# A change to a kernel

A Trainium2 kernel in raw Bass. Each change is traced through the code before it is run; then its result is given, and at the end why.

## The inputs

From the reference program:

~~~python
D_MODEL = 1024
BATCH = 1
SEQ = 256
DEPTH = 2
DEC_BATCH = 1
DEC_SEQ = 64
PAST_LEN = 256
CHUNK = 64
Q_BLOCK = 128
EPS = 1e-6
NEG_INF = -1e30
H_A = 4
DK_A = 32
DV_A = 64
GLA_RANK = 16
GLA_TAU = 16.0
H_D = 4
DK_D = 64
DV_D = 128
H_R = 4
DK_R = 64
DV_R = 64
ROPE_BASE = 10000.0
D_FF = 2816
W_GLA = H_A * DV_A
W_DIFF = H_D * DV_D
W_RET = H_R * DV_R
D_MIX = W_GLA + W_DIFF + W_RET
IN_SPLITS = (GLA_RANK, H_A * DK_A, H_A * DK_A, W_GLA, W_GLA,
             2 * H_D * DK_D, 2 * H_D * DK_D, W_DIFF,
             H_R * DK_R, H_R * DK_R, W_RET, W_RET)
D_IN = 3344
kernel_name = 'hymba_gla_diff_retention_macaron_step'
_drawn_inputs = setup_inputs
def setup_inputs(seed: int = 0) -> dict:
    key = jax.random.key(seed)
    ks = jax.random.split(key, 24)
    f32 = jnp.float32
    def nrm(k, shape, scale):
        return jax.random.normal(k, shape, f32) * scale
    def gain(k, shape):
        return 1.0 + 0.05 * jax.random.normal(k, shape, f32)
    return {
        'x_prompt': nrm(ks[0], (BATCH, SEQ, D_MODEL), 1.0),
        'x_sample': nrm(ks[1], (DEC_BATCH, DEC_SEQ, D_MODEL), 1.0),
        'cache_diff_k': nrm(ks[2], (DEPTH, DEC_BATCH, PAST_LEN, H_D, 2 * DK_D), 1.0),
        'cache_diff_v': nrm(ks[3], (DEPTH, DEC_BATCH, PAST_LEN, H_D, DV_D), 1.0),
        'state_gla': nrm(ks[4], (DEPTH, DEC_BATCH, H_A, DK_A, DV_A), 1.0),
        'state_ret': nrm(ks[5], (DEPTH, DEC_BATCH, H_R, DK_R, DV_R), 1.0),
        'ffn1_norm_pre': gain(ks[6], (DEPTH, D_MODEL)),
        'ffn1_w_up': nrm(ks[7], (DEPTH, D_MODEL, 2 * D_FF), D_MODEL ** -0.5),
        'ffn1_w_down': nrm(ks[8], (DEPTH, D_FF, D_MODEL), D_FF ** -0.5),
        'ffn1_norm_post': gain(ks[9], (DEPTH, D_MODEL)),
        'mix_norm_pre': gain(ks[10], (DEPTH, D_MODEL)),
        'w_in': nrm(ks[11], (DEPTH, D_MODEL, D_IN), D_MODEL ** -0.5),
        'w_gla_a2': nrm(ks[12], (DEPTH, GLA_RANK, H_A * DK_A), GLA_RANK ** -0.5),
        'b_gla_a': nrm(ks[13], (DEPTH, H_A * DK_A), 0.1),
        'gla_norm': gain(ks[14], (DEPTH, H_A, DV_A)),
        'diff_lambda': nrm(ks[15], (DEPTH, 4, DK_D), 0.1),
        'diff_subln': gain(ks[16], (DEPTH, DV_D)),
        'ret_norm': gain(ks[17], (DEPTH, H_R, DV_R)),
        'w_out': nrm(ks[18], (DEPTH, D_MIX, D_MODEL), D_MIX ** -0.5),
        'mix_norm_post': gain(ks[19], (DEPTH, D_MODEL)),
        'ffn2_norm_pre': gain(ks[20], (DEPTH, D_MODEL)),
        'ffn2_w_up': nrm(ks[21], (DEPTH, D_MODEL, 2 * D_FF), D_MODEL ** -0.5),
        'ffn2_w_down': nrm(ks[22], (DEPTH, D_FF, D_MODEL), D_FF ** -0.5),
        'ffn2_norm_post': gain(ks[23], (DEPTH, D_MODEL)),
    }
def setup_inputs(seed=0):
    import zlib
    import numpy as np
    out = dict(_drawn_inputs(seed))
    spreads = {}
    factors = {'diff_lambda': 3.473}
    for name, (base, spread) in spreads.items():
        noise = np.random.default_rng([zlib.crc32(name.encode()), seed]).standard_normal(out[name].shape)
        drawn = base * np.exp(spread * noise) if base else spread * noise
        out[name] = jnp.asarray(drawn.astype(out[name].dtype))
    for name, factor in factors.items():
        out[name] = (out[name] * factor).astype(out[name].dtype)
    return out
~~~

## The kernel

This version passes the check below. Parts that the changes do not touch are left out, as marked.

~~~python
from contextlib import ExitStack
import numpy as np
import concourse.bass as bass
from concourse import mybir
F32 = mybir.dt.float32
F32R = mybir.dt.float32r
U8 = mybir.dt.uint8
ACT = mybir.ActivationFunctionType
ALU = mybir.AluOpType
AX = mybir.AxisListType
P = 128
DEPTH, D, D_FF, D_IN = 2, 1024, 2816, 3344
T_P, T_S, PAST = 256, 64, 256
T = T_P + T_S
KD = D // P
KF = D_FF // P
TOK = (0, 128, 192)
EPS = 1e-6
RANK, H, DK_A, DV_A, DK_D, DV_D, DK_R, DV_R = 16, 4, 32, 64, 64, 128, 64, 64
# ... lines 20 to 23 left out
ROWS = ROW_B + 12
# ... lines 25 to 33 left out
G_F1, G_MIX = 0, KF + KD
G_OUT = G_MIX + N_MIX
G_F2 = G_OUT + N_OUT
# ... lines 37 to 43 stand in the diff
STAT_OF = {"b": 4, "c": 5}
STAT_BANK = {"b": 4, "c": 6}
LEVELS = (128, 64, 32, 16, 8, 4, 2, 1, 0)
SPLITS = DKK + DV + (GV, GV + 1, RV, RV + 1)
ATT = [(h, b) for h in range(H) for b in range(3)]
KEYS = (1, 2, 3)
# ... lines 50 to 52 left out
G_BANK = tuple(v if v < OPENING + 2 else (v - OPENING - 2) % 3 for v in range(N_MIX))
G_PRIOR = tuple(max([w for w in range(v) if G_BANK[w] == G_BANK[v]], default=None) for v in range(N_MIX))
def tile_steps(v, *cuts):
    at = (0,) + cuts + (KD,)
# ... lines 57 to 59 left out
    tile_steps(4, 6)[:1] + [("logit",)] + tile_steps(4, 6)[1:] + P8[5][:1] + [("decay",)] + P8[5][1:] + tile_steps(6) + [("past", 0), ("past", 1), ("rot", 0), ("weight", 0)]
# ... lines 61 to 93 left out
        elif kind in ("tok", "ret_kt"):
# ... lines 95 to 119 left out
        elif kind in ("gla_state", "ret_state"):
            pe.append(kind)
            dve.append(kind)
        elif kind in ("gla_o", "rot", "ret_s", "ret_o"):
# ... lines 124 to 162 left out
def constants():
    parts, at = [], {}
    def add(name, a):
        at[name] = (sum(x.shape[1] for x in parts), a.shape[1])
# ... lines 167 to 203 left out
    mean, pick = np.zeros((P, 8, 44)), np.zeros((P, 8, P))
    for q, (c, w) in ROW_AT.items():
        for h in range(w):
            rows = slice(h * P // w, (h + 1) * P // w)
# ... lines 208 to 221 left out
def build(nc, ins, outs, table_at):
    ctx = ExitStack()
    with ctx:
        def sb(name, shape, dt=F32):
            return ctx.enter_context(nc.sbuf_tensor(name, shape, dt))
        def sem(name):
            return ctx.enter_context(nc.semaphore(name))
# ... lines 229 to 236 left out
        N_PAR = 16 * 10
        NCONST -= 8 * P
        const = sb("const", [P, NCONST])
# ... lines 240 to 246 stand in the diff
        rs = sb("rs", [P, T])
        var = sb("var", [P, 4])
        inv = sb("inv", [P, 4])
        ssum = sb("ssum", [P, T])
# ... lines 251 to 254 left out
        def placer(start):
            here = [start]
            def place(name, shape, dt=F32):
                size = (1 if dt == U8 else 4) * int(np.prod(shape[1:]))
                t = nc.alloc_sbuf_tensor_at(name, shape, dt, offset=here[0])
                here[0] += (size + 31) // 32 * 32
                return t
            return place, here
        place, here = placer(base)
# ... lines 264 to 266 left out
        place, here = placer(region)
# ... lines 268 to 272 left out
        place, here = placer(region)
        x_in = place("x_in", [P, 3, D])
        par_in = place("par_in", [P, P])
        lam_in = place("lam_in", [P, DEPTH, 4, DK_D])
        lam_p = place("lam_p", [P, DEPTH * 2, DK_D])
        place, here = placer(region)
        z0 = here[0]
# ... lines 280 to 287 stand in the diff
        dv_tok = place("dv_tok", [P, 3, H, P])
        gv_tok = place("gv_tok", [P, 3, 256])
        gk_tok = place("gk_tok", [P, 3, P])
        scores = place("scores", [P, H, 4, P])
# ... lines 292 to 294 left out
        kc_t = place("kc_t", [P, H, PAST])
        vc = place("vc", [P, 2, H * P])
        decay = place("decay", [P, T])
        wgt_0 = place("wgt_0", [P, T])
        qk_0 = place("qk_0", [P, 2, T])
# ... lines 300 to 307 stand in the diff
        st_r = place("st_r", [P, 2, 2, DV_R])
# ... lines 309 to 316 stand in the diff
        ps_g, ps_m = ps[:, 0:4, :], ps[:, 4:8, :]
        ps_stat, ps_rs = ps[:, 6, :], ps[:, 7, :]
# ... lines 319 to 323 left out
        def C(name):
            a, n = table_at[name]
            return const[:, a:a + n]
        x_loaded = sem("x_loaded")
# ... lines 328 to 333 stand in the diff
        w_hi, w_lo, w_used = sem("w_hi"), sem("w_lo"), sem("w_used")
        evac = sem("evac")
        x_new = sem("x_new")
        y_norm = sem("y_norm")
        xn_hi, xn_lo = sem("xn_hi"), sem("xn_lo")
        sq_x = sem("sq_x")
        x_sum_hi, x_sum = sem("sum_of_last_squares"), sem("sum_of_squares_of_x")
        x_stat, x_root = sem("mean_square_of_x_replicated"), sem("root_of_mean_square_of_x")
        x_add = sem("x_add")
        ss_mm = sem("ss_mm")
        ss_sqrt = sem("ss_sqrt")
        inv_out = sem("inv_out")
        rs_mm = sem("rs_mm")
        up_mul, silu, prod = sem("gate_scaled"), sem("silu_done"), sem("hidden_product")
        hid_hi, hid_lo = sem("hid_hi"), sem("hid_lo")
        y_sq = sem("y_sq")
        y_acc = sem("y_acc")
        past_in = sem("past_in")
        kv_stored, st_stored = sem("keys_and_values_stored"), sem("states_stored")
        params = sem("params")
        y_stored = sem("y_stored")
        passed = sem("passed")
        x_turn, x_turned, y_turn = sem("x_turned_on_pe"), sem("x_turned_and_copied"), sem("y_turned_on_pe")
        y_rows, y_scaled, y_last = sem("y_rows"), sem("y_rows_scaled"), sem("y_last_rows")
        x_mm = sem("x_mm")
        mem_set = sem("scores_zeroed")
        lam_s = sem("lam_s")
        mix = {k: sem(f"mix_{k}") for k in ("pe", "act", "dve", "pool")}
        place_of = {k: {name: n + 1 for n, name in enumerate(v)} for k, v in MILESTONES.items()}
        reached = {"pe": 0, "act": 0, "dve": 0, "pool": 0}
        def mark(who, instruction, name):
            reached[who] = reached[who] % len(MILESTONES[who]) + 1
            assert place_of[who][name] == reached[who], (who, name, MILESTONES[who][reached[who] - 1])
            instruction.then_inc(mix[who], 1)
# ... lines 368 to 374 left out
        def _(sp):
            def load(l, u, s, src, k):
                sp.wait_ge(w_used, l * UNITS + u + 1)
                sp.dma_start(raw[s][:, 0:k * P].rearrange("p (k c) -> p k c", k=k), src).then_inc(raw_in[s], 16)
# ... lines 379 to 420 left out
        def hi(act, l, u, i=0):
            if u >= UNITS:
                l, u = l + 1, u - UNITS
            if l < DEPTH:
                s, cols = slot(l, u), blocks_of(u) * P
                act.wait_ge(raw_in[s], 16 * i + landed(l, u))
                act.activation(w_h[s][:, 0:cols], raw[s][:, 0:cols], ACT.Copy).then_inc(w_hi, 1)
# ... lines 428 to 435 left out
        def _(pool):
# ... lines 437 to 457 left out
            def qk(l, n):
                cols = slice(0, T_P if LEVELS[n] >= 64 else T)
                after(pool, l, "act", f"weight{n}")
                if n >= 2:
                    after(pool, l, "pe", f"level{n - 2}")
# ... lines 463 to 468 stand in the diff
                sum_x(l, 0)
                if l == 0:
                    for i in range(PIECES):
# ... lines 472 to 477 stand in the diff
                pool.wait_ge(w_used, SLOTS + l * UNITS + U_MIX)
                then_pass(pool)
                pool.dma_start(kc_raw, ins["cache_diff_k"][bass.ds(l, 1), 0].rearrange("a (i p) h d -> p (a i) (h d)", p=P)
# ... lines 481 to 492 stand in the diff
                    if kind == "decay":
                        dist(l, 0)
# ... lines 495 to 505 left out
                    elif kind == "gla_state":
                        after(pool, l, "dve", "gla_state")
                        then_pass(pool)
                        for i, name in enumerate(("prompt", "sample")):
                            pool.dma_start(outs[f"state_gla_{name}"][bass.ds(l, 1), 0].rearrange("a h d v -> (a h d) v"),
                                           st_a[:, i, :]).then_inc(st_stored, 16)
# ... lines 512 to 521 left out
                    elif kind == "ret_state":
                        after(pool, l, "dve", "ret_state")
                        then_pass(pool)
                        for i, name in enumerate(("prompt", "sample")):
                            pool.dma_start(outs[f"state_ret_{name}"][bass.ds(l, 1), 0].rearrange("a (j h) d v -> (a h d) j v", j=2),
                                           st_r[:, i, :, :]).then_inc(st_stored, 16)
# ... lines 528 to 538 left out
        def _(pe):
# ... lines 540 to 570 left out
            def stat_y(l, m):
                pe.wait_ge(y_acc, (l * 3 + m + 1) * (KD - 1) + 2)
                for i in range(3):
                    pe.matmul(ps_stat[:, i:i + 1], ssum[:, TOK[i]:TOK[i] + P], C("ones")[:, 0:1], start=i == 0, stop=False,
                              skip_group_check=True)
                pe.wait_ge(y_sq, (l * 3 + m + 1) * KD)
                for i in range(3):
                    mm = pe.matmul(ps_stat[:, i:i + 1], sq[1][:, TOK[i]:TOK[i] + P], C("ones")[:, 0:1], start=False, stop=True,
                                   skip_group_check=True)
# ... lines 580 to 589 left out
            def ffn(l, u0, g0, norm, n, m):
# ... lines 591 to 615 left out
                if last:
                    pe.wait_ge(evac, l * GROUPS + g0 + KF)
# ... lines 618 to 620 left out
                if last:
                    pe.wait_ge(evac, l * GROUPS + g0 + KF + KD - 1)
                    pe.wait_ge(x_turned, 6)
                    turned(y, Y_BANK, 0, KD - 1, y_turn)
                    pe.wait_ge(evac, l * GROUPS + g0 + KF + KD)
# ... lines 626 to 647 left out
            half_rows = lambda h: slice(64 * (h % 2), 64 * (h % 2) + 64)
            def heads_out(bank, j, sc, v_tok, s0, q0):
                pair = (2 * j, 2 * j + 1)
                out = lambda h: ps[half_rows(h), bank, :]
                v = lambda h, i: v_tok[:, i, h * 64:(h + 1) * 64]
                s = lambda h: sc[:, h, :, :].rearrange("p b c -> p (b c)")
                for h in pair:
                    pe.matmul(out(h)[:, 0:256], v(h, 0), s(h)[:, 256:512], start=True, stop=False, skip_group_check=True)
                for h in pair:
# ... lines 657 to 665 stand in the diff
                    who, name = READER[SHARED[i - 1][0]]
                    after(pe, l, who, f"{name}{SHARED[i - 1][1]}")
                else:
                    pe.wait_ge(evac, l * GROUPS + G_MIX + OPENING)
# ... lines 670 to 676 stand in the diff
                    mark("pe", mm, f"kct{n}")
                elif kind == "logit":
# ... lines 679 to 690 stand in the diff
                        after(pe, l, "pool", f"qk{n}")
                    if n:
                        after(pe, l, "dve", f"score{n - 1}")
# ... lines 694 to 702 left out
                    for tile, at, b in todo:
                        for h in range(H):
# ... lines 705 to 707 left out
                            else:
                                s0 = TOK[tile] + 64 * b
# ... lines 710 to 713 left out
                elif kind == "ketok":
                    after(pe, l, "dve", "k_end")
                    shared_free(l, kind)
                    for i in range(3):
                        mm = pe.transpose(bank3[:, i * P:(i + 1) * P], qk_w[0][:, 1, TOK[i]:TOK[i] + P], C("ident"))
                    mark("pe", mm, "ketok")
                elif kind == "gla_state":
                    after(pe, l, "act", "ketok")
# ... lines 722 to 733 stand in the diff
                        shared_free(l, kind, n)
                    else:
                        after(pe, l, "act", "abs")
                        after(pe, l, "dve", "minus")
                    mark("pe", pe.matmul(ps[:, ROT_BANK[n], 0:T], C("rot"), z[:, RQ + n, :], start=True, stop=True), f"rot{n}")
                elif kind == "ret_s":
# ... lines 740 to 743 left out
                    for at, w, si, ti, st in ((256, 256, 0, 0, True), (0, 128, P, P, False), (128, 128, TOK[2], TOK[2], False)):
                        for hh, bank in ((0, 3), (1, 7)):
                            r = half_rows(hh)
                            mm = pe.matmul(ps[:, bank, at:at + w], k[r, si:si + P], q[r, ti:ti + w], start=st, stop=at == 128,
                                           skip_group_check=True)
# ... lines 749 to 755 left out
                elif kind == "ret_state":
                    after(pe, l, "act", "ret_kt1")
                    after(pe, l, "act", "tok11")
                    shared_free(l, kind)
                    for j in range(2):
                        c = slice(j * P, (j + 1) * P)
# ... lines 762 to 775 stand in the diff
                    mark("pe", pe.matmul(bank3[:, 0:T], C("mean64"), y[:, 6 + n, :], start=True, stop=True), f"ret_mu{n}")
                elif kind == "att_s":
                    h, b = ATT[n]
# ... lines 779 to 795 stand in the diff
                    after(pe, l, *(("act", f"att_t{n - 1}") if n else ("dve", "gla_o1")))
                    for kt in range(KEYS[ATT[n][1]]):
                        p = probs[:, n % 2, kt * P:(kt + 1) * P]
# ... lines 799 to 814 left out
                elif kind == "stat":
# ... lines 816 to 822 left out
                    if n == "a":
                        rows = list(ROW_AT)
# ... lines 825 to 827 left out
                    else:
                        for i in range(3):
                            mm = pe.matmul(ps[:, STAT_BANK[n], T + i:T + i + 1], z[:, STAT_OF[n], TOK[i]:TOK[i] + P], C("head128"), start=True, stop=True,
                                           skip_group_check=True)
                    mark("pe", mm, f"ms_{n}")
                elif kind == "spread":
                    j = HEAD_ORDER.index(n)
                    after(pe, l, "dve", {4: "inv_b", 5: "inv_c"}.get(n, "inv_a"))
# ... lines 836 to 842 stand in the diff
                                           start=True, stop=True)
                    mark("pe", mm, f"spread{n}")
                elif kind == "out":
                    if n == 0:
                        pe.wait_ge(evac, l * GROUPS + G_MIX + N_MIX)
                        after(pe, l, "act", "tok7")
                    opening_step(l, U_OUT, 2, n, HEAD_ORDER, xw_h, xw_l)
            for l in range(DEPTH):
# ... lines 851 to 854 left out
                for kind, *arg in SCHEDULE:
                    if kind == "part":
                        v, k0, k1 = arg
                        if k0 == 0:
                            pe.wait_ge(w_lo, l * UNITS + U_MIX + v + 1)
                            if G_PRIOR[v] is not None:
                                pe.wait_ge(evac, l * GROUPS + G_MIX + G_PRIOR[v] + 1)
# ... lines 862 to 864 left out
                for v in range(OPENING, N_OUT):
                    pe.wait_ge(w_lo, l * UNITS + U_OUT + v + 1)
                    if v >= 6:
                        pe.wait_ge(evac, l * GROUPS + G_OUT + v - 5)
# ... lines 869 to 874 left out
        def _(act):
            act.dma_start(const[:, 0:FIRST], ins["tables"][:, 0:FIRST]).then_inc(x_loaded, 16)
            norms = ("ffn1_norm_pre", "ffn1_norm_post", "mix_norm_pre", "mix_norm_post", "ffn2_norm_pre", "ffn2_norm_post")
            for n, name in enumerate(norms):
                r = n * DEPTH * KD
                act.dma_start(par_in[r:r + DEPTH * KD, :], ins[name].rearrange("l (k p) -> (l k) p", p=P)).then_inc(par_loaded, 16)
            act.dma_start(par_in[ROW_B:ROW_B + DEPTH, :], ins["b_gla_a"]).then_inc(par_loaded, 16)
            act.dma_start(par_in[ROW_GLA:ROW_GLA + 2 * DEPTH, :], ins["gla_norm"].rearrange("l (j h) v -> (l j) (h v)", j=2)
                          ).then_inc(par_loaded, 16)
# ... lines 884 to 890 stand in the diff
            def tile(t, k):
                return t[:, k, :] if isinstance(k, int) else t[:, bass.ds(k, 1), :].rearrange("p a t -> p (a t)")
            def split_hi(l, n, k, src, gain):
                scale = 1.0 if gain is None else gains[l][:, gain, k:k + 1]
                dst = xw_h if gain is None else xn_h
                act.activation(dst[:, k, :], src[:, k, :], ACT.Copy, scale=scale).then_inc(xn_hi, 1)
            def root_x(l, m):
                act.wait_ge(x_stat, l * 3 + m + 1)
                act.activation(sq[0][:, :], ps_stat[:, 0:T], ACT.Sqrt, scale=1.0 / D).then_inc(x_root, 1)
            def root_y(l, m, half):
                act.wait_ge(ss_mm, l * 3 + m + 1)
                act.activation(var[:, 0:3], ps_stat[:, 0:3], ACT.Sqrt, scale=(4.0 if half else 1.0) / D).then_inc(ss_sqrt, 1)
# ... lines 903 to 917 left out
            def y_tile(l, m, i, phase, bank, b, gain, used):
                act.wait_ge(w_used, used)
                act.wait_ge(y_acc, l * 3 * (KD - 1) + (m + (phase * (KD - 1) + 1)))
                act.activation(sq[b][:, :], ps[:, bank, 0:T], ACT.Square).then_inc(y_sq, 1)
                scale = gains[l][:, gain, m:m + 1] if i is None else gains[l][:, gain, bass.ds(m, 1)]
                act.activation(tile(y, m), ps[:, bank, 0:T], ACT.Copy, scale=scale).then_inc(evac, 1)
            def ffn(l, u0, norm, n):
# ... lines 925 to 927 left out
                def up_step(i, q, ahead, late):
# ... lines 929 to 932 left out
                    act.activation(gate[q][:, :], gate[q][:, :], ACT.Silu).then_inc(silu, 1)
# ... lines 934 to 936 left out
                    act.activation(tile(hid_h, v), up[q][:, :], ACT.Copy).then_inc(hid_hi, 1)
# ... lines 938 to 960 left out
                if last:
                    for hf in range(2):
                        act.wait_ge(x_turn, hf + 1)
                        for i in range(3):
                            r, c = half(i, hf)
                            act.activation(x_out[:, r, c], ps[:, X_BANK[2 * i + hf], :], ACT.Copy).then_inc(x_turned, 1)
# ... lines 967 to 974 left out
            def mixer_step(l, kind, n):
                bank3 = ps[:, 3, :]
                rows3 = bank3[:, 0:3 * P].rearrange("p (i c) -> p i c", i=3)
# ... lines 978 to 986 left out
                elif kind == "logit":
                    after(act, l, "pe", "logit")
                    mark("act", act.activation(wgt[0][:, :], ps[:, 7, 0:T], ACT.Abs, bias=smalls[l][:, C_BIAS:C_BIAS + 1]), "abs")
                    act.drain()
                    act.activation(wgt[0][:, :], wgt[0][:, :], ACT.Exp, scale=-1.0)
                    act.drain()
# ... lines 993 to 1008 left out
                elif kind == "gla_keys":
                    mark("act", act.activation(q_s[:, :], decay[:, T_P:T], ACT.Exp, scale=1.0 / 16), "from_start")
                    for i, t in enumerate((T_P - 1, T - 1)):
                        act.activation(tiny[:, i:i + 1], decay[:, t:t + 1], ACT.Copy, scale=1.0 / 16)
                        act.activation(tiny[:, 2 + i:3 + i], decay[:, t:t + 1], ACT.Exp, scale=1.0 / 16)
                    act.drain()
                    after(act, l, "pool", "qk6")
                    act.activation(wgt[0][:, 0:T_P], decay[:, 0:T_P], ACT.Exp, scale=-1.0 / 16, bias=tiny[:, 0:1])
# ... lines 1017 to 1026 stand in the diff
                    after(act, l, "dve", f"att_max{n}")
                    for m in range(2 if b < 2 else 1):
                        p = probs[:, s, m * keys:(m + 1) * keys]
                        i = act.activation(p, p, ACT.Exp, bias=tiny[:, 8 + 2 * s + m:9 + 2 * s + m],
                                           accum_out=tiny[:, 12 + 2 * s + m:13 + 2 * s + m])
                    mark("act", i, f"att_e{n}")
                elif kind == "att_t":
                    keys = KEYS[ATT[n][1]]
# ... lines 1035 to 1044 left out
                elif kind == "squares":
                    act.drain()
# ... lines 1047 to 1054 left out
                elif kind == "root":
                    dst, src = (root_a, bank3[0:44, 0:T]) if n == "a" else (var_h[:, STAT_OF[n] - 4, :], ps[:, STAT_BANK[n], T:T + 3])
                    after(act, l, "pe", f"ms_{n}")
# ... lines 1058 to 1064 stand in the diff
                elif kind == "ahead":
                    for v in (4, 5):
                        hi(act, l, U_OUT + v)
# ... lines 1068 to 1098 left out
            for hf in range(2):
                r, c = half(2, hf)
                act.wait_ge(y_turn, hf + 1)
                act.activation(x_in[:, r, c], ps[:, Y_BANK[4 + hf], :], ACT.Copy, scale=inv[:, 2:3]).then_inc(y_scaled, 1)
# ... lines 1103 to 1108 left out
        def _(dve):
            dve.sem_inc(y_acc, 2)
            for k in range(KD):
                if k == 2:
                    dve.wait_ge(par_mm, 1)
                    rows = ps_m[:, 2, 0:ROWS]
# ... lines 1115 to 1256 left out
            def rows_out(l, m):
# ... lines 1258 to 1261 left out
                for hf in range(2):
                    dve.wait_ge(y_turn, hf + 1)
                    for i in range(2):
                        r, c = half(i, hf)
                        dve.scalar_tensor_tensor(x_out[:, r, c], ps[:, Y_BANK[2 * i + hf], :], inv[:, i:i + 1], x_out[:, r, c],
                                                 ALU.mult, ALU.add).then_inc(y_rows, 1)
            def mixer_step(l, kind, n):
                bank3 = ps[:, 3, :]
# ... lines 1270 to 1273 left out
                elif kind == "decay":
                    dve.drain()
                    after(dve, l, "act", "softplus")
                    dve.tensor_tensor(qk_w[0][:, 1, :], qk_w[0][:, 0, :], wgt[0][:, :], ALU.subtract)
                    dve.drain()
# ... lines 1279 to 1283 left out
                elif kind == "level":
# ... lines 1285 to 1289 left out
                    elif n == 1:
                        dve.drain()
# ... lines 1292 to 1295 left out
                    else:
                        dve.drain()
# ... lines 1298 to 1308 left out
                elif kind == "gla_keys":
                    after(dve, l, "act", "from_start")
                    mark("dve", dve.tensor_tensor(q_s[:, :], q_s[:, :], z[:, GQ, T_P:T], ALU.mult), "q_start")
                    after(dve, l, "act", "to_end")
                    after(dve, l, "pe", "level6")
# ... lines 1314 to 1324 stand in the diff
                    after(dve, l, "pe", f"gla_o{n}")
                    mark("dve", dve.tensor_copy(y[:, n, :], ps[:, 5 + n, 0:T]), f"gla_o{n}")
                elif kind == "att_s":
                    h, b = ATT[n]
                    keys, s = KEYS[b] * P, n % 2
# ... lines 1330 to 1338 left out
                    dve.drain()
                    mark("dve", dve.tensor_reduce(tiny[:, 8 + 2 * s:8 + 2 * s + maps], pr, axis=AX.X, op=ALU.max, negate=True),
                         f"att_max{n}")
                elif kind == "att_a":
                    b, s = ATT[n][1], n % 2
                    keys = KEYS[b] * P
# ... lines 1345 to 1349 left out
                    dve.drain()
                    if b < 2:
                        p1 = probs[:, s, keys:2 * keys]
                        dve.tensor_scalar(p1, p1, inv_p[:, 1:2], smalls[l][:, C_LAM:C_LAM + 1], ALU.mult, ALU.mult)
                        dve.drain()
# ... lines 1355 to 1358 left out
                elif kind == "rot":
                    zt, t = z[:, RQ + n, :], y[:, 7, :]
                    after(dve, l, "pe", f"rot{n}")
                    dve.drain()
                    dve.tensor_tensor(t, ps[:, ROT_BANK[n], 0:T], C("sin"), ALU.mult)
                    dve.tensor_tensor(zt, zt, C("cos"), ALU.mult)
                    dve.drain()
                    mark("dve", dve.tensor_tensor(zt, zt, t, ALU.add), f"rot{n}")
                elif kind == "ret_dec":
                    dve.drain()
# ... lines 1369 to 1379 left out
                elif kind == "ret_state":
                    after(dve, l, "pe", "ret_state")
                    for j in range(2):
                        for hh in range(2):
                            r = slice(64 * hh, 64 * hh + 64)
# ... lines 1385 to 1391 stand in the diff
                    after(dve, l, "pe", f"ret_o{n}")
                    mark("dve", dve.tensor_copy(y[:, 6 + n, :], bank3[:, 0:T]), f"ret_o{n}")
                elif kind == "ret_mu":
                    dve.drain()
                    after(dve, l, "pe", f"ret_mu{n}")
                    mark("dve", dve.tensor_tensor(y[:, 6 + n, :], y[:, 6 + n, :], bank3[:, 0:T], ALU.subtract), f"ret_xc{n}")
                elif kind == "root":
# ... lines 1399 to 1404 stand in the diff
                        i = dve.tensor_tensor(inv_2[32:44, :], inv_a[32:44, :], inv_2[32:44, :], ALU.subtract)
                    else:
                        i = dve.reciprocal(inv_h[:, STAT_OF[n] - 4, :], var_h[:, STAT_OF[n] - 4, :])
                    mark("dve", i, f"inv_{n}")
                elif kind == "spread":
# ... lines 1410 to 1413 left out
                    i = dve.scalar_tensor_tensor(y[:, n, :], y[:, n, :], smalls[l][:, gains_at[n]:gains_at[n] + 1],
                                                 ps[:, 4 + HEAD_ORDER.index(n) % 2, 0:T], ALU.mult, ALU.mult)
# ... lines 1416 to 1422 stand in the diff
                elif kind == "ahead":
                    for v in (4, 5):
                        lo(dve, l, U_OUT + v)
            for l in range(DEPTH):
# ... lines 1427 to 1433 left out
                def z_tile(v):
                    src = ps[:, G_BANK[v], 0:T]
# ... lines 1436 to 1446 stand in the diff
                    lambda_final()
                for v in (6, 7):
# ... lines 1449 to 1466 left out
                dve.wait_ge(evac, l * GROUPS + G_OUT + N_OUT)
# ... lines 1468 to 1482 left out
def kernel(**inputs):
# ... lines 1484 to 1489 left out
    arrays, ins, outs = {}, {}, {}
    for name in _INS + ["tables", "masks"]:
        a = _np.ascontiguousarray(tables if name == "tables" else masks if name == "masks" else inputs[name])
        arrays[f"in_{name}_dram"] = a
        ins[name] = nc.dram_tensor(f"in_{name}_dram", a.shape, _mybir.dt.from_np(a.dtype), kind="ExternalInput").ap()
    for name, shape in _OUTS.items():
        outs[name] = nc.dram_tensor(f"out_{name}_dram", shape, F32, kind="ExternalOutput").ap()
# ... lines 1497 to 1499 left out
~~~

## The check

Each version is built for the chip and then run in the instruction-level simulator with its race detector on. The run must end, and the outputs must be finite and agree with the reference within bounds. A version can fail by a data race, a semaphore race, a deadlock, NaN or inf, wrong values, a read of memory that it has not written, or a refusal by the build. The simulator fills memory that was never written with NaN and refuses most reads of bytes that still belong to an earlier tile. The race detector takes semaphore waits and drains, with what follows from them, as order. Queue order serves between TensorE's matmuls and transposes, except in the row-tile case below; on another engine it does not order a compute instruction's write after an earlier compute instruction's read, whatever the distance. It also counts as data races, when nothing orders them, two engines on one PSUM bank and 32-partition quadrant, reads included; two matmuls from different row tiles of one tiling mode into one bank and quadrant; and two Pool instructions in which different Q7 cores both read or both write the same 16 partitions, the cores being counted from each operand's start partition. A wait on an engine's compute instruction covers its earlier compute instructions. Most reads of SBUF or PSUM bytes last written under another tensor's name are refused, padding included.

## Change 1, to the kernel above

~~~diff
--- before.py
+++ after.py
@@ -37,7 +37,8 @@
 GROUPS = G_F2 + KF + KD
 GQ, GK, GV, RQ, RK, RV, GR, RG = 0, 1, 2, 4, 6, 8, 22, 24
 DQ, DKK, DV = (10, 13, 16, 19), (11, 14, 17, 20), (12, 15, 18, 21)
-NZ = 26
+NZ = 22
+PLACE = [sum(j not in DQ for j in range(i)) for i in range(26)]
 W_IN_TILE = (0, 1, 2, 3, 18, 19, 20, 21, 22, 23, 6, 10, 14, 7, 11, 15, 8, 12, 16, 9, 13, 17, 4, 5, 24, 25)
 ROW_AT = {0: (0, 2), 1: (2, 2), 6: (4, 2), 7: (6, 2), 2: (8, 1), 3: (9, 1)}
 HEAD_ORDER = (2, 3, 4, 5, 0, 1, 6, 7)
@@ -240,7 +241,7 @@
         pick = sb("pick", [P, 8, P], F32R)
         mask = sb("mask", [P, (6 + 2) * 96], U8)
         par = sb("par", [P, DEPTH, PARAMS])
-        a2 = sb("a2", [RANK, DEPTH, P])
+        a2 = sb("a2", [P, DEPTH, P])
         lam_e = sb("lam_e", [P, DEPTH * 2])
         gains = [par[:, l, 0:6 * KD].rearrange("p (a k) -> p a k", a=6) for l in range(DEPTH)]
         smalls = [par[:, l, 6 * KD:PARAMS] for l in range(DEPTH)]
@@ -280,8 +281,8 @@
         z = place("z", [P, NZ, T])
         xw_h = nc.alloc_sbuf_tensor_at("xw_h", [P, KD, T], F32R, offset=z0)
         xw_l = nc.alloc_sbuf_tensor_at("xw_l", [P, KD, T], F32R, offset=z0 + 4 * KD * T)
-        scores_r = nc.alloc_sbuf_tensor_at("scores_r", [P, H, 4, P], F32, offset=z0 + 4 * DQ[3] * T)
-        assert 4 * P * H <= (NZ - DQ[3]) * T and 2 * KD <= DQ[2]
+        scores_r = nc.alloc_sbuf_tensor_at("scores_r", [P, H, 4, P], F32, offset=z0 + 4 * PLACE[DV[2]] * T)
+        assert 4 * P * H <= (NZ - PLACE[DV[2]]) * T and 2 * KD <= PLACE[DKK[3]]
         rv_tok = place("rv_tok", [P, 3, 256])
         rk_tok = place("rk_tok", [P, 3, 256])
         dk_tok = place("dk_tok", [P, 3, H, P])
@@ -300,8 +301,10 @@
         alr = ssum_x
         wgt = [wgt_0, ssum]
         qk_w = [qk_0, sq_2[:, :].rearrange("p (a t) -> p a t", a=2)]
-        s0_a = place("s0_a", [P, DV_A])
-        s0_r = place("s0_r", [P, 2, DV_R])
+        s0_a = place("s0_a", [P, 2, P])
+        s0_r = place("s0_r", [P, 2, P])
+        qz0 = here[0]
+        qz = place("qz", [P, 2, 2 * T])
         q_s = place("q_s", [P, T_S])
         q_r = place("q_r", [P, 2, T_S])
         st_a = place("st_a", [P, 2, DV_A])
@@ -309,8 +312,8 @@
         tiny = place("tiny", [P, 32])
         var_h = place("var_h", [P, 2, 3])
         inv_h = place("inv_h", [P, 2, 3])
-        root_a, inv_a = z[0:44, DQ[2], :], z[0:44, DKK[2], :]
-        inv_2 = nc.alloc_sbuf_tensor_at("inv_2", [P, T], F32R, offset=z0 + 4 * DV[2] * T)
+        root_a, inv_a = qz[0:44, 0, 0:T], qz[0:44, 0, T:2 * T]
+        inv_2 = nc.alloc_sbuf_tensor_at("inv_2", [P, T], F32R, offset=qz0)
         assert here[0] <= nc.sbuf_usable_end, (here[0], nc.sbuf_usable_end)
         kc_raw = scores[:, :, :, :].rearrange("p h b c -> p (h b c)")[:, 0:2 * H * P].rearrange("p (i c) -> p i c", i=2)
         ps = ctx.enter_context(nc.psum_tensor("ps", [P, 8, 512], F32))
@@ -328,6 +331,7 @@
         par_loaded, lam_loaded = sem("parameters_loaded"), sem("lambda_and_a2_loaded")
         tables_loaded = sem("tables_loaded")
         pick_loaded = sem("pick_loaded")
+        zeroed = sem("a2_and_pick_zeroed")
         masks_loaded = sem("masks_loaded")
         par_mm = sem("par_mm")
         raw_in = [sem(f"raw_in{s}") for s in range(SLOTS)]
@@ -463,6 +467,8 @@
                 w = wgt[n % 2][:, cols].rearrange("p (o t) -> p o t", o=1)
                 mark("pool", pool.tensor_tensor(qk_w[n % 2][:, :, cols], z[:, GQ:GQ + 2, cols], w.broadcast_to([P, 2, w.shape[2]]),
                                                 ALU.mult), f"qk{n}")
+            pool.memset(a2[:, :, :], 0.0).then_inc(zeroed, 1)
+            pool.memset(pick[:, :, :].bitcast(F32), 0.0).then_inc(zeroed, 1)
             for v in range(2):
                 lo(pool, 0, v)
             for l in range(DEPTH):
@@ -472,6 +478,7 @@
                         pool.wait_ge(w_used, SLOTS + 8 + 5 * i)
                         a, b = FIRST + i * (NCONST - FIRST) // PIECES, FIRST + (i + 1) * (NCONST - FIRST) // PIECES
                         pool.dma_start(const[:, a:b], ins["tables"][:, a:b]).then_inc(tables_loaded, 16)
+                    pool.wait_ge(zeroed, 2)
                     pool.dma_start(pick[0:44, :, :].rearrange("p a b -> p (a b)"), ins["tables"][0:44, NCONST:]).then_inc(pick_loaded, 16)
                     pool.wait_ge(w_used, SLOTS + 8 + 5 * PIECES)
                     pool.dma_start(mask[:, :], ins["masks"]).then_inc(masks_loaded, 16)
@@ -481,12 +488,20 @@
                                ).then_inc(past_in, 16)
                 pool.dma_start(vc[:, :, :], ins["cache_diff_v"][bass.ds(l, 1), 0].rearrange("a (i p) h d -> p (a i) (h d)", p=P)
                                ).then_inc(past_in, 16)
-                pool.dma_start(s0_a[:, :], ins["state_gla"][bass.ds(l, 1), 0].rearrange("a h d v -> (a h d) v")
-                               ).then_inc(past_in, 16)
-                pool.dma_start(s0_r[:, :, :], ins["state_ret"][bass.ds(l, 1), 0].rearrange("a (j h) d v -> (a h d) j v", j=2)
-                               ).then_inc(past_in, 16)
                 add_y(l, 0)
                 sum_x(l, 1)
+                pool.memset(s0_a[:, :, :], 0.0)
+                pool.memset(s0_r[:, :, :], 0.0).then_inc(zeroed, 1)
+                pool.wait_ge(zeroed, 3 + l)
+                for h in range(H):
+                    pool.dma_start(s0_a[32 * h:32 * h + 32, h // 2, 64 * (h % 2):64 * (h % 2) + 64], ins["state_gla"][l, 0, h]
+                                   ).then_inc(past_in, 16)
+                for hh in range(2):
+                    pool.dma_start(s0_r[64 * hh:64 * hh + 64, :, 64 * hh:64 * hh + 64],
+                                   ins["state_ret"][l, 0].rearrange("(j h) d v -> h d j v", j=2)[hh]).then_inc(past_in, 16)
+                pool.memset(qz[:, :, :], 0.0)
+                pool.memset(gk_tok[:, 2, :], 0.0)
+                pool.memset(rk_tok[:, 2, :], 0.0)
                 pool.memset(near[:, :, :], 0.0)
                 for kind, *arg in SCHEDULE:
                     n = arg[0] if arg else None
@@ -657,9 +672,7 @@
                     pe.matmul(out(h)[:, 128:256], v(h, 1), s(h)[:, 0:128], start=False, stop=False, skip_group_check=True)
                 for h in pair:
                     pe.matmul(out(h)[:, 256:320], v(h, 2), s(h)[:, 192:256], start=False, stop=False, skip_group_check=True)
-                for h in pair:
-                    mm = pe.matmul(out(h)[:, 256:320], s0(h), q0(h), start=False, stop=True, skip_group_check=True)
-                return mm
+                return pe.matmul(ps[:, bank, 256:320], s0[:, j, :], q0, start=False, stop=True, skip_group_check=True)
             def shared_free(l, kind, n=""):
                 i = SHARED.index((kind, n))
                 if i:
@@ -670,7 +683,7 @@
             def mixer_step(l, kind, n):
                 bank3 = ps[:, 3, :]
                 if kind == "past":
-                    pe.wait_ge(past_in, (l + 1) * 64)
+                    pe.wait_ge(past_in, l * 128 + 32)
                     pe.wait_ge(evac, l * GROUPS + G_MIX + OPENING + n + 1)
                     for h in range(H):
                         mm = pe.transpose(ps_m[:, n, h * P:(h + 1) * P], kc_raw[:, n, h * P:(h + 1) * P], C("ident"))
@@ -679,12 +692,12 @@
                     pe.wait_ge(evac, l * GROUPS + G_MIX + 1)
                     if l == 0:
                         pe.wait_ge(lam_loaded, 32)
-                    mark("pe", pe.matmul(ps[:, 7, 0:T], a2[:, l, :], alr[0:RANK, :], start=True, stop=True), "logit")
+                    mark("pe", pe.matmul(ps[:, 7, 0:T], a2[:, l, :], alr[:, :], start=True, stop=True), "logit")
                 elif kind == "tok":
                     pe.wait_ge(evac, l * GROUPS + G_MIX + SPLITS[n] + 2)
                     shared_free(l, kind, n)
                     for i in range(3):
-                        mm = pe.transpose(bank3[:, i * P:(i + 1) * P], z[:, SPLITS[n], TOK[i]:TOK[i] + P], C("ident"))
+                        mm = pe.transpose(bank3[:, i * P:(i + 1) * P], z[:, PLACE[SPLITS[n]], TOK[i]:TOK[i] + P], C("ident"))
                     mark("pe", mm, f"tok{n}")
                 elif kind == "level":
                     if n < 8:
@@ -722,12 +735,12 @@
                     after(pe, l, "dve", "score8")
                     for i in range(2):
                         pe.matmul(ps[:, 4, 0:256], gk_tok[:, i, :], gv_tok[:, i, :], start=i == 0, stop=i == 1)
-                    mark("pe", pe.matmul(ps[:, 4, 256:512], gk_tok[64:128, 2, :], gv_tok[64:128, 2, :], start=True, stop=True,
+                    mark("pe", pe.matmul(ps[:, 4, 256:512], gk_tok[:, 2, :], gv_tok[:, 2, :], start=True, stop=True,
                                          skip_group_check=True), "gla_state")
                 elif kind == "gla_o":
                     after(pe, l, "act", "placed")
-                    rows = lambda h: slice(h * 32, h * 32 + 32)
-                    mark("pe", heads_out(5 + n, n, scores, gv_tok, lambda h: s0_a[rows(h), :], lambda h: q_s[rows(h), :]), f"gla_o{n}")
+                    pe.wait_ge(past_in, (l + 1) * 128)
+                    mark("pe", heads_out(5 + n, n, scores, gv_tok, s0_a, q_s[:, :]), f"gla_o{n}")
                 elif kind == "rot":
                     pe.wait_ge(evac, l * GROUPS + G_MIX + RQ + n + 2)
                     if n >= 2:
@@ -762,14 +775,13 @@
                         for i in range(2):
                             pe.matmul(bank3[:, 2 * j * P:(2 * j + 1) * P], rk_tok[:, i, c], rv_tok[:, i, c], start=i == 0, stop=i == 1,
                                       skip_group_check=True)
-                        mm = pe.matmul(bank3[:, (2 * j + 1) * P:(2 * j + 2) * P], rk_tok[64:128, 2, c], rv_tok[64:128, 2, c],
+                        mm = pe.matmul(bank3[:, (2 * j + 1) * P:(2 * j + 2) * P], rk_tok[:, 2, c], rv_tok[:, 2, c],
                                        start=True, stop=True, skip_group_check=True)
                     mark("pe", mm, "ret_state")
                 elif kind == "ret_o":
                     after(pe, l, "dve", f"ret_s{n}")
                     shared_free(l, kind, n)
-                    mark("pe", heads_out(3, n, scores_r, rv_tok, lambda h: s0_r[half_rows(h), h // 2, :],
-                                         lambda h: q_r[half_rows(h), h // 2, :]), f"ret_o{n}")
+                    mark("pe", heads_out(3, n, scores_r, rv_tok, s0_r, q_r[:, n, :]), f"ret_o{n}")
                 elif kind == "ret_mu":
                     after(pe, l, "dve", f"ret_o{n}")
                     shared_free(l, kind, n)
@@ -779,17 +791,14 @@
                     keys = KEYS[b] * P
                     pe.wait_ge(evac, l * GROUPS + G_MIX + DKK[h] + 2)
                     after(pe, l, "dve", f"att_max{n - 1}" if n else "gla_o1")
+                    k = z[:, PLACE[DKK[h]], :]
                     if b < 2:
-                        for m in range(2):
-                            r = half_rows(m)
-                            mm = pe.matmul(ps[:, 4 + m, 0:keys], z[r, DQ[h], TOK[b]:TOK[b] + P], z[r, DKK[h], 0:keys], start=True, stop=True)
+                        for m, at in ((0, TOK[b]), (1, T + T_S + TOK[b])):
+                            mm = pe.matmul(ps[:, 4 + m, 0:keys], qz[:, h % 2, at:at + P], k[:, 0:keys], start=True, stop=True)
                     else:
-                        for at, w in ((0, PAST), (PAST, P)):
-                            for m in range(2):
-                                r = half_rows(m)
-                                kk = z[r, DKK[h], TOK[2]:T] if at else kc_t[r, h, :]
-                                mm = pe.matmul(ps[r, 4, at:at + w], z[r, DQ[h], T_P:T], kk, start=True, stop=True,
-                                               skip_group_check=True)
+                        both = qz[:, h % 2, T_P:T + T_S]
+                        pe.matmul(ps[:, 4, 0:PAST], both, kc_t[:, h, :], start=True, stop=True, skip_group_check=True)
+                        mm = pe.matmul(ps[:, 4, PAST:keys], both, k[:, TOK[2]:T], start=True, stop=True, skip_group_check=True)
                     mark("pe", mm, f"att_s{n}")
                 elif kind == "att_t":
                     after(pe, l, "dve", f"att_a{n}")
@@ -836,7 +845,7 @@
                     after(pe, l, "dve", f"head{HEAD_ORDER[j - 2]}" if j >= 2 else "att_max11")
                     bank = 4 + j % 2
                     if n in ROW_AT:
-                        mm = pe.matmul(ps[:, bank, 0:T], pick[0:44, n, :], inv_2[0:44, :], start=True, stop=True)
+                        mm = pe.matmul(ps[:, bank, 0:T], pick[:, n, :], inv_2[:, :], start=True, stop=True)
                     else:
                         for i in range(3):
                             mm = pe.matmul(ps[:, bank, TOK[i]:TOK[i] + P], inv_h[:, n - 4, i:i + 1].broadcast_to([P, P]), C("ident"),
@@ -884,7 +893,8 @@
             act.dma_start(par_in[ROW_ATT:ROW_ATT + DEPTH, :], ins["diff_subln"]).then_inc(par_loaded, 16)
             act.dma_start(par_in[ROW_RET:ROW_RET + 2 * DEPTH, :], ins["ret_norm"].rearrange("l (j h) v -> (l j) (h v)", j=2)
                           ).then_inc(par_loaded, 16)
-            act.dma_start(a2[:, :, :], ins["w_gla_a2"].rearrange("l r c -> r l c")).then_inc(lam_loaded, 16)
+            act.wait_ge(zeroed, 1)
+            act.dma_start(a2[0:RANK, :, :], ins["w_gla_a2"].rearrange("l r c -> r l c")).then_inc(lam_loaded, 16)
             act.dma_start(lam_in[:, :, :, :].rearrange("p l a b -> p (l a b)"),
                           ins["diff_lambda"].rearrange("(o l) a b -> o (l a b)", o=1).broadcast_to([P, DEPTH * 4 * DK_D])
                           ).then_inc(lam_loaded, 16)
@@ -1017,10 +1027,12 @@
                     mark("act", act.activation(wgt[0][:, T_P:T], decay[:, T_P:T], ACT.Exp, scale=-1.0 / 16, bias=tiny[:, 1:2]), "to_end")
                 elif kind == "ketok":
                     after(act, l, "pe", "ketok")
-                    mark("act", act.activation(gk_tok[:, :, :], rows3, ACT.Copy), "ketok")
+                    act.activation(gk_tok[:, 0:2, :], rows3[:, 0:2, :], ACT.Copy)
+                    mark("act", act.activation(gk_tok[64:128, 2, :], rows3[64:128, 2, :], ACT.Copy), "ketok")
                 elif kind == "ret_kt":
                     after(act, l, "pe", f"ret_kt{n}")
-                    mark("act", act.activation(rk_tok[:, :, n * P:(n + 1) * P], rows3, ACT.Copy), f"ret_kt{n}")
+                    act.activation(rk_tok[:, 0:2, n * P:(n + 1) * P], rows3[:, 0:2, :], ACT.Copy)
+                    mark("act", act.activation(rk_tok[64:128, 2, n * P:(n + 1) * P], rows3[64:128, 2, :], ACT.Copy), f"ret_kt{n}")
                 elif kind == "att_s":
                     b, s = ATT[n][1], n % 2
                     keys = KEYS[b] * P
@@ -1058,7 +1070,7 @@
                     mark("act", act.activation(dst, src, ACT.Sqrt, bias=C("eps")[0:44 if n == "a" else P, :]), f"sqrt_{n}")
                 elif kind == "gates":
                     act.wait_ge(evac, l * GROUPS + G_MIX + N_MIX)
-                    mark("act", act.activation(z[:, GR:GR + 4, :], z[:, GR:GR + 4, :], ACT.Silu), "gates")
+                    mark("act", act.activation(z[:, PLACE[GR]:PLACE[GR] + 4, :], z[:, PLACE[GR]:PLACE[GR] + 4, :], ACT.Silu), "gates")
                 elif kind == "spread":
                     after(act, l, "dve", f"head{n}")
                     split_hi(l, 2, n, y, None)
@@ -1314,11 +1326,11 @@
                     mark("dve", dve.tensor_tensor(qk_w[0][:, 1, :], z[:, GK, :], wgt[0][:, :], ALU.mult), "k_end")
                 elif kind == "gla_state":
                     after(dve, l, "pe", "gla_state")
-                    dve.wait_ge(past_in, (l + 1) * 64)
+                    dve.wait_ge(past_in, (l + 1) * 128)
                     for h in range(H):
                         r, c = slice(32 * h, 32 * h + 32), slice(64 * h, 64 * h + 64)
                         dve.tensor_copy(st_a[r, 0, :], ps[r, 4, c])
-                        i = dve.scalar_tensor_tensor(st_a[r, 1, :], s0_a[r, :], tiny[r, 3:4], ps[r, 4, 256 + 64 * h:320 + 64 * h],
+                        i = dve.scalar_tensor_tensor(st_a[r, 1, :], s0_a[r, h // 2, 64 * (h % 2):64 * (h % 2) + 64], tiny[r, 3:4], ps[r, 4, 256 + 64 * h:320 + 64 * h],
                                                      ALU.mult, ALU.add)
                     mark("dve", i, "gla_state")
                 elif kind == "gla_o":
@@ -1385,7 +1397,7 @@
                             g = float((1.0 - 2.0 ** (-5.0 - (2 * j + hh))) ** T_S)
                             at = 2 * j * P + 64 * hh
                             dve.tensor_copy(st_r[r, 0, j, :], bank3[r, at:at + 64])
-                            i = dve.scalar_tensor_tensor(st_r[r, 1, j, :], s0_r[r, j, :], g, bank3[r, at + P:at + P + 64],
+                            i = dve.scalar_tensor_tensor(st_r[r, 1, j, :], s0_r[r, j, 64 * hh:64 * hh + 64], g, bank3[r, at + P:at + P + 64],
                                                          ALU.mult, ALU.add)
                     mark("dve", i, "ret_state")
                 elif kind == "ret_o":
@@ -1399,6 +1411,8 @@
                     after(dve, l, "act", f"sqrt_{n}")
                     if n == "a":
                         dve.reciprocal(inv_a, root_a)
+                        dve.drain()
+                        dve.memset(inv_2[:, :].bitcast(F32), 0.0)
                         dve.drain()
                         dve.tensor_copy(inv_2[0:44, :], inv_a)
                         dve.drain()
@@ -1416,7 +1430,7 @@
                     if n in (0, 1, 6, 7):
                         dve.drain()
                         after(dve, l, "act", "gates")
-                        i = dve.tensor_tensor(y[:, n, :], y[:, n, :], z[:, GR + n if n < 2 else RG + n - 6, :], ALU.mult)
+                        i = dve.tensor_tensor(y[:, n, :], y[:, n, :], z[:, PLACE[GR + n if n < 2 else RG + n - 6], :], ALU.mult)
                     mark("dve", i, f"head{n}")
                 elif kind == "lo":
                     split_lo(l, 2, n, y, None, HEAD_ORDER.index(n))
@@ -1436,11 +1450,18 @@
                     scale = DK_A ** -0.5 if v - 1 == GQ else 0.125 if v - 1 in DQ + (RK, RK + 1) else None
                     dve.wait_ge(w_used, SLOTS + l * UNITS + U_MIX + v + 1)
                     if v == 0:
-                        dve.tensor_tensor(alr[0:RANK, :], src[0:RANK, :], rs[0:RANK, :], ALU.mult).then_inc(evac, 1)
+                        dve.tensor_tensor(alr[:, :], src, rs[:, :], ALU.mult).then_inc(evac, 1)
+                    elif v - 1 in DQ:
+                        b = DQ.index(v - 1) % 2
+                        dve.scalar_tensor_tensor(qz[0:64, b, 0:T], src[0:64, :], scale, rs[0:64, :], ALU.mult, ALU.mult)
+                        dve.scalar_tensor_tensor(qz[64:128, b, T:T + T_S], src[64:128, T_P:T], scale, rs[64:128, T_P:T],
+                                                 ALU.mult, ALU.mult)
+                        dve.scalar_tensor_tensor(qz[64:128, b, T + T_S:2 * T], src[64:128, 0:T_P], scale, rs[64:128, 0:T_P],
+                                                 ALU.mult, ALU.mult).then_inc(evac, 1)
                     elif scale is None:
-                        dve.tensor_tensor(z[:, v - 1, :], src, rs[:, :], ALU.mult).then_inc(evac, 1)
+                        dve.tensor_tensor(z[:, PLACE[v - 1], :], src, rs[:, :], ALU.mult).then_inc(evac, 1)
                     else:
-                        dve.scalar_tensor_tensor(z[:, v - 1, :], src, scale, rs[:, :], ALU.mult, ALU.mult).then_inc(evac, 1)
+                        dve.scalar_tensor_tensor(z[:, PLACE[v - 1], :], src, scale, rs[:, :], ALU.mult, ALU.mult).then_inc(evac, 1)
                 for v in range(OPENING):
                     z_tile(v)
                 if l == 0:
~~~

### Trace

1. Hunks in order.
 - `NZ` 26→22 and `PLACE`: the DQ tiles leave `z`.
 - `a2` grows to 128 partitions.
 - `scores_r` moves to `PLACE[DV[2]]`.
 - `s0_a` and `s0_r` become [P,2,P]; `qz` is new, [P,2,2T].
 - `root_a`, `inv_a`, `inv_2` move into `qz`.
 - New semaphore `zeroed`, with Pool memsets of `a2`, `pick`, `s0_*`, `qz`, `gk_tok[:,2]`, `rk_tok[:,2]`.
 - State loads become six DMAs on `past_in`, issued after `sum_x(l, 1)`.
 - PE: full-height matmuls in `heads_out`, `logit`, states, `att_s`, `spread`; `past` waits for `l * 128 + 32`, `gla_o` for `(l + 1) * 128`.
 - ACT: `a2` load waits on `zeroed`; `ketok` and `ret_kt` copy in two parts.
 - DVE: state slices, `inv_2` memset, `alr` at 128 rows, DQ evacuation into `qz`.

2. `PLACE`: four DQ indices are removed, so `PLACE[25]` = 25−4 = 21 and NZ = 22 fits. GQ to RV stay below 10 and are unchanged, which fits their unmodified uses. `PLACE[GR]` = 18 and `PLACE[RG]` = 20, so the contiguous `+4` of `gates` covers 18..21. Closed.

3. `scores_r`: `PLACE[18]` = 18−3 = 15, 7 tiles × 320 = 2240 ≥ 2048, and 2·KD = 16 ≤ `PLACE[20]` = 16. Both asserts hold. The overlay now begins with DV[2] where it began with DQ[3], so `z_tile(19)` must now come after the last read of the `scores_r` bytes that it overwrites. Where part 19 stands relative to `ret_o0` is in the left-out schedule. Not decided.

4. `zeroed`: `a2` memset gives 1, `pick` memset 2, and `s0_r` memset 3 in layer 0 and 4 in layer 1. The waits are 1 (ACT), 2 (Pool before the `pick` load) and `3 + l`. All increments come from Pool, in its order, and a wait on a compute instruction covers earlier compute instructions, so `s0_a`'s unsignalled memset is covered by that of `s0_r`. Closed; no cycle either, since the first two memsets wait on nothing printed.

5. `logit` over 128 rows: are rows 16..127 of `alr` written? `z_tile(0)` now writes all of `alr` from `src`. `load` fills `k*P` columns of `raw`, so weight blocks are 128 wide; whether the PE step for tile 0 uses all 128 is in left-out lines. `a2` rows 16..127 are zero, so finite values drop out. The width cannot be settled from the printed lines, but the load width favours finite data.

6. `heads_out`: the single matmul `s0[:, j, :]` × `q0` replaces two half-row matmuls. For gla j=0, `s0_a` holds head 0 at rows 0..31, columns 0..63, and head 1 at rows 32..63, columns 64..127; the rest is zero. Column c lands on partition c, matching `half_rows`. For ret, `s0_r[64hh.., j, 64hh..]` gives head 2j+hh, also block diagonal. Correct values. The earlier matmuls on each half opened the bits, and PE order serves for the column tiles. Closed.

7. `att_s`, b<2: `qz[:, h%2]` columns 0..T hold m=0 with rows 64..127 zero. Columns T..T+63 hold sample rows of m=1, and T+64..2T hold prompt rows of m=1. For m=1, `at = T + T_S + TOK[b]` = 384 or 512, giving 128 prompt columns ending at 640 = 2T. For b=2, `T_P:T+T_S` = 256:384 gives 64 sample columns of m=0 and then 64 of m=1, matching output halves 0..63 and 64..127. `keys` = 384 equals PAST + 128. Correct. The `qz` memset reaches DVE through later Pool marks such as `qk0`, and the reuse of buffer 0 by head 2 depends on part order; both hang on the left-out schedule.

8. `inv_2` sits on `root_a`'s bytes. `dve.reciprocal(inv_a, root_a)`, drain, memset, drain, copy: the read of `root_a` is over before the memset, and `inv_a` lies at columns T..2T. All 128 rows of `inv_2` and `pick` are written before the full-height `spread`. Closed.

9. `ketok` and `ret_kt`: rows 0..63 of block 2 are left at zero from the Pool memset, and ACT writes rows 64..127. ACT's `ketok` follows DVE `k_end`, after the levels that wait on Pool's `qk`, hence after the memset. The state matmul then adds only zeros for rows 0..63. Closed for gk.

10. `past_in`: increments per layer are kc 16, vc 16, four `s0_a` loads 64, two `s0_r` loads 32, total 128. `gla_o` and DVE's `gla_state` wait for `(l + 1) * 128`, the whole sum, so only full landing meets those. DVE's `ret_state` reads `s0_r` after PE's mark, which follows in its turn. Totals are consistent.

11. The partial wait `pe.wait_ge(past_in, l * 128 + 32)` is different. Can 32 be reached without both kc and vc? The Trainium skill's DMA page states that a DMA's 16 increments come from engines finishing independently, that two DMAs are not ordered even on one queue, and that with several in flight on one semaphore a threshold can be met by the later one's completions. In layer 0, Pool issues kc and vc, runs `add_y(l, 0)` and `sum_x(l, 1)`, memsets, then waits only `pool.wait_ge(zeroed, 3 + l)`, a count of its own memsets, and issues six more DMAs on the same `past_in`. No printed line there waits on `past_in` itself.

12. So the count 32 can be made of early increments from several loads, those of an `s0_a` load among them, with kc still outstanding on another engine; PE would then transpose a `kc_raw` that has not fully landed. Before the change the wait was `(l + 1) * 64`, the sum of all four loads, which no subset could reach. Does the delay by `add_y` and `sum_x` help? It makes misfortune unlikely in time but is not an order, unless those left-out helpers wait on `past_in`, which nothing printed suggests. Layer 1 repeats this with 160 against 128..256.

13. Could PE pass its wait before the six loads are issued? Nothing printed makes their issue wait for PE's `past`: in layer 0 they stand before Pool's schedule loop. They can therefore be in flight while PE waits, and the ambiguity stands.

14. Weighing: the block-diagonal arithmetic, `PLACE`, `zeroed` and `inv_2` hold. Undecided are the schedule-dependent reuse of `qz` and the wider `scores_r` overlay. The printed fault is the partial-count wait on `past_in`, which later DMAs can satisfy; it exists on every schedule and is met at `past` 0 in layer 0, before any attention or retention reuse. The forecast is a semaphore race.

Verdict before the run: it fails with a semaphore race (chance of passing: 9 in 100).

### Result

The version failed with a semaphore race.

~~~text
SemaphoreRace: PE (I-1976) waits for semaphore $139 past_in >= 32, which can be met by Pool (I-770) (incremented it to 16), Pool (I-771) (incremented it to 32) and also by Pool (I-801) (incremented it to 112), Pool (I-802) (incremented it to 128): on hardware the wait may pass after either.
~~~

## Trying a fix

Steps 11 to 13 found this fault. PE (I-1976) is the `past` wait for 32; Pool (I-770) and (I-771) match kc and vc, while (I-801) and (I-802), at 112 and 128, match the two `s0_r` loads. The later state loads need a semaphore of their own.

~~~diff
--- before.py
+++ after.py
@@ -354,4 +354,5 @@
         y_acc = sem("y_acc")
         past_in = sem("past_in")
+        states_in = sem("states_in")
         kv_stored, st_stored = sem("keys_and_values_stored"), sem("states_stored")
         params = sem("params")
@@ -496,8 +497,8 @@
                 for h in range(H):
                     pool.dma_start(s0_a[32 * h:32 * h + 32, h // 2, 64 * (h % 2):64 * (h % 2) + 64], ins["state_gla"][l, 0, h]
-                                   ).then_inc(past_in, 16)
+                                   ).then_inc(states_in, 16)
                 for hh in range(2):
                     pool.dma_start(s0_r[64 * hh:64 * hh + 64, :, 64 * hh:64 * hh + 64],
-                                   ins["state_ret"][l, 0].rearrange("(j h) d v -> h d j v", j=2)[hh]).then_inc(past_in, 16)
+                                   ins["state_ret"][l, 0].rearrange("(j h) d v -> h d j v", j=2)[hh]).then_inc(states_in, 16)
                 pool.memset(qz[:, :, :], 0.0)
                 pool.memset(gk_tok[:, 2, :], 0.0)
@@ -684,5 +685,5 @@
                 bank3 = ps[:, 3, :]
                 if kind == "past":
-                    pe.wait_ge(past_in, l * 128 + 32)
+                    pe.wait_ge(past_in, (l + 1) * 32)
                     pe.wait_ge(evac, l * GROUPS + G_MIX + OPENING + n + 1)
                     for h in range(H):
@@ -740,5 +741,5 @@
                 elif kind == "gla_o":
                     after(pe, l, "act", "placed")
-                    pe.wait_ge(past_in, (l + 1) * 128)
+                    pe.wait_ge(states_in, (l + 1) * 96)
                     mark("pe", heads_out(5 + n, n, scores, gv_tok, s0_a, q_s[:, :]), f"gla_o{n}")
                 elif kind == "rot":
@@ -1327,5 +1328,5 @@
                 elif kind == "gla_state":
                     after(dve, l, "pe", "gla_state")
-                    dve.wait_ge(past_in, (l + 1) * 128)
+                    dve.wait_ge(states_in, (l + 1) * 96)
                     for h in range(H):
                         r, c = slice(32 * h, 32 * h + 32), slice(64 * h, 64 * h + 64)
~~~

Each layer now adds 32 to `past_in` from kc and vc, and 96 to `states_in` from six state loads, so every printed wait counts its whole set. Layer 1's loads follow Pool's `w_used` wait, which likely puts them after layer 0's waits. One more semaphore should fit. The main risk is a second fault that the race hid: the reuse of `qz`, the wider `scores_r` overlay, or unwritten rows of `alr`, all resting on left-out lines. Chance of passing: 70 in 100.

The patched version passed the check.

The run confirms that no reported fault remains, though the patched version was not run on a chip. The patch cures the fault at the cost of one more semaphore: kc and vc can still be awaited without the state loads. That layer 1's loads are ordered after layer 0's waits, or after the loads that those waits count, rests on left-out lines; the passed check found no race there. In the forecast, "the wider `scores_r` overlay" is false: it still takes 2048 words and only starts elsewhere. Its worries about reuse and unwritten rows were guesses at left-out lines.

## Why change 1 failed

The rule is in the message and in the Trainium skill's DMA page: completions are unordered, and DMAs in flight on one semaphore can fill each other's count. Before the change the wait took the full sum of the layer's loads, so no subset could meet it.

A chip could meet the fault too (not run): the wait could pass with `kc_raw` not yet fully landed, and PE would transpose bytes that the load has not yet written.

The trace in hindsight. Steps 11 to 13 decided it, and they hold. Step 14 calls the `scores_r` overlay wider, yet it still takes 2048 words within seven tiles of `z` and only begins at `DV[2]` in place of `DQ[3]`. Step 12's mix with increments of an `s0_a` load is an example; the message sets the first two increments against the last two.

Steps 3, 5 and 7 left schedule or width doubts on left-out lines. The patched version keeps the lines in doubt unchanged, so the check found no fault in them. Step 5's lean on the load width was a guess, and step 10's order of `ret_state` after the state wait rests on the left-out `SCHEDULE`.

To carry over. When DMAs are added to a semaphore that already counts other loads, check every wait on it. Each increment that a wait does not count must be ordered after that wait, or after the increments that it counts have arrived; otherwise the count does not tell which load has landed. Here either a separate semaphore or such an order serves, as does a wait for the full sum.
